# A change to a kernel

A Trainium2 kernel in raw Bass. Each change is traced through the code before it is run; then its result is given, and at the end why.

## The inputs

From the reference program:

~~~python
D_MODEL = 1024
BATCH = 1
SEQ = 512
DEPTH = 2
GRID_W = 64
CTX_LEN = 256
N_MIXERS = 2
N_HEADS = 16
HEAD_DIM = D_MODEL // N_HEADS
NA_KH = 8
NA_KW = 16
SWA_KV_HEADS = 4
SWA_GROUP = N_HEADS // SWA_KV_HEADS
SWA_WINDOW = 128
SWA_BLOCK = 128
D_FF = 4 * D_MODEL
ROPE_BASE = 10000.0
NORM_EPS = 1e-6
NEG_INF = -1e30
N_NA_LAYERS = (DEPTH + 1) // 2
N_SWA_LAYERS = DEPTH // 2
EPS = 1e-6
DA_HEADS = 8
DA_QK_DIM = 64
DA_V_DIM = 2 * DA_QK_DIM
DA_WIDTH = DA_HEADS * DA_V_DIM
Q_BLOCK = 128
ML_HEADS = 4
ML_QK_DIM = 128
ML_V_DIM = 256
ML_WIDTH = ML_HEADS * ML_V_DIM
ML_CHUNK = 128
CONV_WIDTH = 4
SG_GROUPS = 8
SG_CHUNK = 128
SG_WIDTH = 2 * D_MODEL
SG_GROUP_DIM = SG_WIDTH // SG_GROUPS
EVEN_SIZES = (
    DA_HEADS * 2 * DA_QK_DIM,
    DA_HEADS * 2 * DA_QK_DIM,
    DA_WIDTH,
    DA_WIDTH,
    2 * ML_HEADS * ML_QK_DIM,
    ML_WIDTH,
    ML_HEADS,
    ML_HEADS,
    ML_WIDTH,
    ML_WIDTH,
)
EVEN_IN = sum(EVEN_SIZES)
ODD_SIZES = (SG_WIDTH, SG_WIDTH, SG_WIDTH)
def setup_inputs(seed=0):
    out = dict(first_inputs(seed))
    for name, value in second_inputs(seed + 1).items():
        if name != "x":
            out[name + "_2"] = value
    return out
def setup_inputs(seed=0):
    import zlib
    import numpy as np
    out = dict(_drawn_inputs(seed))
    spreads = {}
    factors = {'g_mix': 8.0,
     'g_mlp': 2.837,
     'na_q_gain': 8.0,
     'na_k_gain': 8.0,
     'na_rpb': 8.0,
     'swa_q_gain': 8.0,
     'swa_k_gain': 8.0,
     'swa_sink': 8.0,
     'l0_b_igate_2': 64.0,
     'l0_conv_b_2': 28.59,
     'l0_lambda_q1_2': 18.622,
     'l0_lambda_k1_2': 3.608,
     'l0_lambda_q2_2': 3.496,
     'l0_lambda_k2_2': 200.0,
     'l1_sg_norm_g_2': 29.44,
     'l0_pre_g_2': 3.869,
     'l0_b_fgate_2': 3.567,
     'l0_da_head_g_2': 8.0,
     'l0_ml_head_g_2': 8.0,
     'l0_post_g_2': 6.79,
     'l1_pre_g_2': 4.105,
     'l1_b_spatial_2': 7.535,
     'l1_post_g_2': 7.058}
    for name, (base, spread) in spreads.items():
        noise = np.random.default_rng([zlib.crc32(name.encode()), seed]).standard_normal(out[name].shape)
        drawn = base * np.exp(spread * noise) if base else spread * noise
        out[name] = __import__('jax').numpy.asarray(drawn.astype(out[name].dtype))
    for name, factor in factors.items():
        out[name] = (out[name] * factor).astype(out[name].dtype)
    return out
~~~

## The kernel

This version passes the check below. Parts that the changes do not touch are left out, as marked.

~~~python
from contextlib import ExitStack
import numpy as np
import concourse.bass as bass
from concourse import mybir
ALU = mybir.AluOpType
ACT = mybir.ActivationFunctionType
F32 = mybir.dt.float32
F32R = mybir.dt.float32r
AX_X = mybir.AxisListType.X
P = 128
DM = 1024
KT = DM // P
LAT = 512
CTX = 256
TOK = LAT + CTX
HEADS = 16
DH = 64
PAIRS = HEADS // 2
# ... lines 19 to 53 left out
        self.sem, self.base = sem, CREDIT
    def plan(self, before=(), body=(), rounds=0, after=()):
# ... lines 56 to 60 left out
    def at(self, name, i=None, back=0):
        before, body, after = self.parts
        if name in before:
            return self.base + before.index(name) + 1
        if name in after:
            return self.base + len(before) + len(body) * self.rounds + after.index(name) + 1
        const = self.base + len(before) + body.index(name) + 1 - back * len(body)
        return i * len(body) + const
    def so_far(self, i=None):
        before, body, _ = self.parts
# ... lines 71 to 83 left out
        before, body, _ = self.parts
# ... lines 85 to 110 left out
def allocate(nc, ctx):
# ... lines 112 to 116 left out
    m.sem = sem
# ... lines 118 to 130 left out
    m.bank = ctx.enter_context(nc.psum_tensor("bank", [P, 8, 512], F32))
# ... lines 132 to 135 left out
    m.A, m.D, m.G, m.E = (Steps(sem(x)) for x in
                          ("scalar_steps", "vector_steps", "gpsimd_steps", "tensor_steps"))
# ... lines 138 to 162 left out
def prefetch_loop(sp, m, rounds, widths, last=0):
    k = len(widths)
    loads = [CHUNK] * 2 + widths[2:]
    def one_round(i, count):
        for u in range(count):
# ... lines 168 to 184 left out
        ins = eng.tensor_tensor(m.wl[:, s, w], m.raw[:, s, w], m.wh[:, s, w].bitcast(F32), ALU.subtract)
# ... lines 186 to 342 left out
        ins = eng.tensor_tensor(m.wl[:, s, w], m.raw[:, s, w], m.wh[:, s, w].bitcast(F32), ALU.subtract)
# ... lines 344 to 426 left out
def prologue(nc, m):
    A, D, E = m.A, m.D, m.E
    FIRST = 8
    with ExitStack() as ctx:
# ... lines 431 to 445 left out
        with nc.Block() as block:
# ... lines 447 to 494 left out
            def _(dve):
# ... lines 496 to 516 left out
                for n, (name, f) in enumerate((("q_na", DH ** -0.5), ("q_swa", DH ** -0.5),
# ... lines 518 to 544 left out
class Modulation:
# ... lines 546 to 553 left out
    def half(i, j):
        return (4 + 6 * i + j), 26 + 3 * i + (0, 0, 1, 2, 2, 1)[j], (0, 1, 0, 0, 1, 1)[j]
# ... lines 556 to 563 left out
        m, at = self.m, self.step
# ... lines 565 to 598 left out
def mlp_stage(nc, m, layer, tok, rstd, first, second):
# ... lines 600 to 602 left out
    with ExitStack() as ctx:
# ... lines 604 to 642 left out
        with nc.Block() as block:
            @block.sync
            def _(sp):
                if ada:
# ... lines 647 to 650 left out
                    def modulation(i, j):
                        h, chunk, part = ada.half(i, j)
# ... lines 653 to 811 left out
            def _(dve):
# ... lines 813 to 840 left out
                def modulation(i, j):
                    h, chunk, part = ada.half(i, j)
# ... lines 843 to 908 left out
class Attention:
    def __init__(self, sb, m, units, s_sb, sink=None, kn="kn", v_step="e_v"):
        self.m, self.units, self.s_sb, self.sink, self.kn, self.v_step = m, units, s_sb, sink, kn, v_step
        n = len(units)
        self.n = n
        self.per = n // len({u["head"] for u in units})
# ... lines 915 to 919 left out
        for u in range(n):
# ... lines 921 to 929 left out
            if u % self.per == self.per - 1:
                hd = u // self.per
                a += [f"yh{hd}"]
# ... lines 933 to 936 left out
    def near(self, u):
        return self.units[u]["near"]
    def max_names(self, u):
        return ([f"add{u}", f"ml{u}"] if self.near(u) else []) + [f"mc{u}", f"m{u}"] + (
            [f"mn{u}"] if self.sink is not None else [])
    def exp_names(self, u):
        return ([f"xa{u}"] if self.near(u) else []) + ([f"xs{u}"] if self.sink is not None else []) + [f"x{u}"]
    def norm_names(self, u):
        return ([f"sum{u}"] if self.near(u) else []) + [f"r{u}", f"n{u}"]
# ... lines 946 to 949 left out
    def soft(self, act, i, u):
# ... lines 951 to 954 left out
        if self.near(u):
            w = self.near(u)[1] - self.near(u)[0]
# ... lines 957 to 962 left out
    def act(self, act, i, banks, pt_copies, y_rows, yh, y_tok, between):
        m, A = self.m, self.m.A
        self.soft(act, i, 0)
        for u in range(self.n):
# ... lines 967 to 970 left out
            for dst, src in pt_copies(u, m.lin[banks.buffer(f"pt{u}")]):
# ... lines 972 to 975 left out
            if u % self.per == self.per - 1:
# ... lines 977 to 980 left out
                act.activation(yh(hd), m.lin[banks.buffer(f"y{hd}")][rows_, 0:y_tok], ACT.Copy).then_inc(
                    *A.mark(f"yh{hd}"))
    def maximum(self, dve, i, u, mask, ready):
        m, D = self.m, self.m.D
        bank, st = m.lin[2 + u % 2], self.stat[:, u, :]
# ... lines 986 to 988 left out
        near = self.near(u)
        if near:
            w = near[1] - near[0]
# ... lines 992 to 1005 left out
        elif near:
# ... lines 1007 to 1010 left out
    def normalise(self, dve, i, u):
# ... lines 1012 to 1014 left out
        w = self.near(u)[1] - self.near(u)[0] if self.near(u) else 0
# ... lines 1016 to 1026 left out
    def dve(self, dve, i, banks, mask, ready, y_rows, yh, yl, y_tok):
# ... lines 1028 to 1030 left out
        for u in range(self.n):
# ... lines 1032 to 1034 left out
            if u % self.per == self.per - 1:
                hd = u // self.per
                dve.wait_ge(m.A.sem, m.A.at(f"yh{hd}", i))
                own(dve, D, i)
                dve.tensor_tensor(yl(hd), m.lin[banks.buffer(f"y{hd}")][y_rows(hd), 0:y_tok],
                                  yh(hd).bitcast(F32), ALU.subtract).then_inc(*D.mark(f"e_y{hd}"))
    def scores(self, pe, i, u, query, keys):
# ... lines 1042 to 1045 left out
        bank, near = m.lin[2 + u % 2], self.near(u)
        if near:
            pe.matmul(bank[:, 0:near[1] - near[0]], query(u), keys(u, near[0], near[1]), start=True,
# ... lines 1049 to 1051 left out
    def pe(self, pe, i, banks, query, keys, weigh):
# ... lines 1053 to 1055 left out
        for u in range(self.n):
# ... lines 1057 to 1059 left out
            freed = banks.freed(f"pt{u}", i)
            if freed[0] is m.A.sem:
                pe.wait_ge(*freed)
            w = self.near(u)[1] - self.near(u)[0] if self.near(u) else 0
            cols = range(LAT - w, TOK, P)
            out = m.lin[banks.buffer(f"pt{u}")]
# ... lines 1066 to 1068 left out
            if u % self.per == self.per - 1:
                hd = u // self.per
                pe.wait_ge(m.A.sem, m.A.at(f"e_pt{u}", i))
                weigh(hd, m.lin[banks.buffer(f"y{hd}")]).then_inc(*m.E.mark(f"y{hd}"))
# ... lines 1073 to 1076 left out
        ins = dve.scalar_tensor_tensor(out=m.h[:, n, a:b], in0=m.lin[buffer][:, a:b],
                                       scalar=m.mod[:, layer, gate, n, w:w + 1], in1=m.h[:, n, a:b],
                                       op0=ALU.mult, op1=ALU.add)
# ... lines 1080 to 1082 left out
    def __init__(self, sem, base=0):
        self.sem, self.base = sem, base
    def at(self, n):
        return self.sem, self.base + n
class Linear:
    def __init__(self, m, banks, done, free):
        self.banks, self.done, self.free = [m.bank[:, b, :] for b in banks], done, free
        self.count = len(self.banks)
    def out(self, n):
        return self.banks[n % self.count]
    def ready(self, n):
        return self.done.at(n + 1)
    def before(self, n):
        return self.free[n % self.count].at(n // self.count)
    def read(self, n):
        return self.free[n % self.count].at(n // self.count + 1)
def na_stage(nc, m):
    A, D, E = m.A, m.D, m.E
    QK, NEAR = 3, 4
    with ExitStack() as ctx:
        sb = scratch(nc, ctx, m)
        v = sb("v", [P, 2, 6, 2 * P])
        yh, yl = sb("y_hi", [P, 4, TOK], F32R), sb("y_lo", [P, 4, TOK], F32R)
# ... lines 1106 to 1109 left out
        e = sb("e", [P, 2, LOC + CTX])
        pt = sb("pt", [P, 2, LOC + CTX])
# ... lines 1112 to 1115 left out
        after = Stats(m, (qkn[:, 0, 0, :], qkn[:, 0, 1, :]), qkn[:, 1, 0, :], m.rstd[:, :])
        def count(name):
            return Count(m.sem("na_" + name))
        chunk_in = [Count(m.first_in), count("chunk_in1")]
        chunk_hi, chunk_lo = Count(m.sem("na_chunk_hi"), -1), Count(m.sem("na_chunk_lo"), -1)
        bias_in, bias_last_in = count("bias_in"), count("bias_last_in")
        lin_done, lin_free = count("lin_done"), [count("lin_free0"), count("lin_free1")]
        squared, rstd_done, qk_done = count("squared"), count("rstd"), count("qk_normed")
        scored, turned, weighed, maxed, exped, copied, inverted, normed = (m.shared(n) for n in PER_UNIT)
        max_parts, summed = count("max_parts"), count("summed")
        y_high, set_free = count("y_high"), count("set_free")
# ... lines 1127 to 1140 left out
        for n, at in ((3, (1, 3)), (4, (7,)), (5, (9,)), (6, (12,)), (7, (14,)), (8, (17,)), (9, (19,)), (10, (22,)),
                      (11, (24,)), (12, (27,)), (13, (29,)), (14, (32, 33)), (15, (34, 36))):
# ... lines 1143 to 1162 left out
        use = {x: n for n, x in enumerate(order)}
# ... lines 1164 to 1170 left out
        def banks(G):
            return m.bank[:, 2 + 2 * (G % 3):4 + 2 * (G % 3), :]
        def half(hd):
            return slice(DH * hd, DH * hd + DH)
        WHOLE, UPPER, LOWER = slice(0, P), slice(0, DH), slice(DH, P)
# ... lines 1176 to 1186 left out
        with nc.Block() as block:
# ... lines 1188 to 1258 left out
            def _(act):
# ... lines 1260 to 1273 left out
                def rstd(i, p):
                    n = use["qk", i, summed_sq[p]]
                    act.wait_ge(*lin.ready(n))
                    act.activation(sq[:, p, :], lin.out(n), ACT.Ln, bias=m.misc[:, 0:1],
                                   scale=1.0 / DH).then_inc(lin.free[n % 2].sem)
# ... lines 1279 to 1295 left out
                def exps(G):
                    i, t = groups[G]
                    s, st = banks(G), stat[:, G % 2, :]
# ... lines 1299 to 1301 left out
                    if t < NEAR:
# ... lines 1303 to 1305 left out
                        for hd in range(2):
                            ins = act.activation(e[:, hd, LOC:LOC + CTX], s[:, hd, LOC:LOC + CTX], ACT.Exp,
                                                 bias=st[:, 4 + hd:5 + hd], accum_out=st[:, 10 + hd:11 + hd])
                    else:
                        for hd in range(2):
                            for c in range(2):
                                q = 2 * hd + c
                                ins = act.activation(e[:, hd, c * CTX:c * CTX + CTX],
                                                     s[:, hd, c * CTX:c * CTX + CTX], ACT.Exp,
                                                     bias=st[:, 4 + q:5 + q], accum_out=st[:, 8 + q:9 + q])
                    ins.then_inc(exped.sem)
                def copy(G):
# ... lines 1318 to 1321 left out
                    act.activation(pt[:, :, :], banks(G), ACT.Copy).then_inc(copied.sem)
                def high_y(G):
                    i, t = groups[G]
                    act.wait_ge(*weighed.at(G + 1))
                    if t < NEAR:
                        ins = act.activation(grid(yh[:, i % 4, 0:LAT])[:, :, 16 * t:16 * t + 16],
                                             columns_as_rows(banks(G)[:, 0, 0:P]), ACT.Copy)
                    else:
                        ins = act.activation(yh[:, i % 4, LAT:TOK], banks(G)[:, 0, 0:CTX], ACT.Copy)
                    ins.then_inc(y_high.sem)
# ... lines 1332 to 1377 left out
            def _(dve):
                def normalise_qk(i, p):
# ... lines 1380 to 1384 left out
                    else:
                        for x in range(2):
                            y, c = qk_part(i, p)[:, x, :], slice(x * CTX, x * CTX + CTX)
# ... lines 1388 to 1390 left out
                def maximum(G):
                    i, t = groups[G]
                    s, st = banks(G), stat[:, G % 2, :]
# ... lines 1394 to 1404 left out
                    dve.tensor_reduce(st[:, 2:4], s[:, :, LOC:LOC + CTX], AX_X, ALU.max, negate=True)
# ... lines 1406 to 1413 left out
                def normalise(G):
# ... lines 1415 to 1417 left out
                    if t < NEAR:
# ... lines 1419 to 1422 left out
                        for hd in range(2):
                            x = e[:, hd, local(t).start:LOC + CTX]
                            ins = dve.tensor_scalar(x, x, st[:, 12 + hd:13 + hd], None, ALU.mult)
                    else:
                        dve.reciprocal(st[:, 12:16], st[:, 8:12]).then_inc(inverted.sem)
                        dve.wait_ge(*inverted.at(G + 1))
                        for q in range(4):
                            x = e[:, q // 2, q % 2 * CTX:q % 2 * CTX + CTX]
                            ins = dve.tensor_scalar(x, x, st[:, 12 + q:13 + q], None, ALU.mult)
                    ins.then_inc(normed.sem)
                def low_y(G):
                    i, t = groups[G]
                    dve.wait_ge(*y_high.at(G + 1))
                    if t < NEAR:
                        hi, lo = (grid(y[:, i % 4, 0:LAT])[:, :, 16 * t:16 * t + 16] for y in (yh, yl))
                        o = columns_as_rows(banks(G)[:, 0, 0:P])
                    else:
                        hi, lo = (y[:, i % 4, LAT:TOK] for y in (yh, yl))
                        o = banks(G)[:, 0, 0:CTX]
                    dve.tensor_tensor(lo, o, hi.bitcast(F32), ALU.subtract).then_inc(set_free.sem)
                def gated(j, x):
# ... lines 1444 to 1446 left out
                    for u in range(3):
# ... lines 1448 to 1454 left out
                        else:
                            for k in (2 * x, 2 * x + 1):
                                ins = dve.scalar_tensor_tensor(
                                    out=m.h[:, k, LAT:TOK], in0=lin.out(n)[:, k % 2 * CTX:k % 2 * CTX + CTX],
# ... lines 1459 to 1499 left out
            def _(pe):
# ... lines 1501 to 1517 left out
                def qk(i, p):
# ... lines 1519 to 1525 left out
                    for x in ((p,) if p < 2 else (0, 1)):
                        a, b = (0, LAT) if p < 2 else (LAT, TOK)
                        o = out if p < 2 else out[:, x * CTX:x * CTX + CTX]
# ... lines 1529 to 1553 left out
                def output(j, x):
# ... lines 1555 to 1558 left out
                    pe.wait_ge(*set_free.at(G + 1))
                    w = [t[:, fill[f] % 2, :].rearrange("p (a n) -> p a n", a=2) for t in (m.wh, m.wl)]
                    for u in range(3):
                        n = use["wo", j, 3 * x + u]
                        pe.wait_ge(*lin.before(n))
                        for k in ((2 * x + u,) if u < 2 else (2 * x, 2 * x + 1)):
                            a, b = (0, LAT) if u < 2 else (LAT, TOK)
                            o = lin.out(n) if u < 2 else lin.out(n)[:, k % 2 * CTX:k % 2 * CTX + CTX]
                            for p in range(2):
                                y = (2 * j + p) % 4
                                c = slice(k * P, k * P + P)
                                ins = mm3(pe, o, w[0][:, p, c], w[1][:, p, c], yh[:, y, a:b], yl[:, y, a:b], p == 0,
                                          p == 1)
                        ins.then_inc(lin_done.sem)
                def scores(G):
                    i, t = groups[G]
                    s = banks(G)
                    if t == 0:
                        pe.wait_ge(*qk_done.at(QK * i + QK))
                    if G >= 3:
                        pe.wait_ge(*set_free.at(G - 2))
                    q, k = qkn[:, i % 2, 0, :], qkn[:, i % 2, 1, :]
                    if t < NEAR:
                        c = slice(t * P, t * P + P)
                        a, b = (GRID_H * x for x in NA_KEYS[t])
                        for o, keys in ((local(t), slice(a, b)), (slice(LOC, LOC + CTX), slice(LAT, TOK))):
                            for hd in range(2):
                                r = half(hd)
                                ins = pe.matmul(s[:, hd, o], q[r, c], k[r, keys], start=True, stop=True)
                    else:
                        for c in range(2):
                            for hd in range(2):
                                r = half(hd)
                                ins = pe.matmul(s[:, hd, c * CTX:c * CTX + CTX], q[r, LAT + c * P:LAT + c * P + P],
                                                k[r, LAT:TOK], start=True, stop=True)
                    ins.then_inc(scored.sem)
                def turn(G):
                    i, t = groups[G]
                    s = banks(G)
                    pe.wait_ge(*normed.at(G + 1))
                    for hd in range(2):
# ... lines 1600 to 1604 left out
                        else:
                            for b in range(2):
                                for c in range(2):
                                    o = (2 * b + c) * P
                                    ins = pe.transpose(s[:, hd, o:o + P],
                                                       e[:, hd, c * CTX + b * P:c * CTX + b * P + P], cst(m, "ident"))
                    ins.then_inc(turned.sem)
                def weigh(G):
                    i, t = groups[G]
                    s, vp = banks(G), v[:, i // 2 % 2, :, i % 2 * P:i % 2 * P + P]
# ... lines 1615 to 1618 left out
                    if t < NEAR:
                        blocks = [(tile, keys) for _, tile, keys in LOCAL[t]] + [(4, WHOLE), (5, WHOLE)]
                        for b, (tile, keys) in enumerate(blocks):
                            for hd in range(2):
                                r = half(hd)
                                ins = pe.matmul(s[r, 0, 0:P], vp[keys, tile, r], pt[keys, hd, b * P:b * P + P],
                                                start=(b == 0), stop=(b == 3))
                    else:
                        for b in range(2):
                            for hd in range(2):
                                r = half(hd)
                                ins = pe.matmul(s[r, 0, 0:CTX], vp[:, 4 + b, r], pt[:, hd, b * CTX:b * CTX + CTX],
# ... lines 1631 to 1689 left out
def key_loads(m, at):
    out = []
    for g in range(KV_HEADS):
        part = slice(g % 2 * DH, g % 2 * DH + DH)
# ... lines 1694 to 1696 left out
def swa_stage(nc, m, rstd_u):
    A, D, E = m.A, m.D, m.E
    TILES, PRE = 4, N_ADA + 3 * PAIRS + 32
    with ExitStack() as ctx:
        sb = scratch(nc, ctx, m)
        v = sb("v", [P, 6, KV_HEADS * DH])
        kt = sb("k_rotated", [P, KV_HEADS, TOK])
        qt = sb("q_rotated", [P, 2, 2, LAT])
        yh, yl = sb("y_hi", [P, 4, LAT], F32R), sb("y_lo", [P, 4, LAT], F32R)
# ... lines 1706 to 1708 left out
        e = sb("e", [P, 2, 3 * P + 1 + CTX])
# ... lines 1710 to 1712 left out
                     lambda k, w: m.mod[:, 1, 0, k, w:w + 1], [pt[:, n, :] for n in range(3)] + [e[:, n, 0:LAT] for n in range(2)])
        after = late_stats(m)
        def count(name):
            return Count(m.sem("swa_" + name))
        chunk_in = [count("chunk_in0"), count("chunk_in1")]
        chunk_hi, chunk_lo = count("chunk_hi"), count("chunk_lo")
        tables_in = count("tables_in")
# ... lines 1720 to 1726 stand in the diff
        lin = Linear(m, (0, 1), lin_done, lin_free)
        A.plan()
        D.plan()
        E.plan()
        m.G.plan()
        fills = [("q", 0), ("kk", 0), ("vv", 0), ("q", 1), ("q", 2), ("wo", 0), ("q", 3), ("wo", 1), ("wo", 2), ("wo", 3)]
        beside = {0: ("kk", 1), 1: ("q", 1), 2: ("q", 2), 3: ("wo", 0), 4: ("q", 3), 5: ("wo", 1), 6: ("wo", 2),
# ... lines 1734 to 1754 left out
        use = {x: n for n, x in enumerate(order)}
# ... lines 1756 to 1759 left out
        units = [(i, t) for i in range(PAIRS) for t in range(TILES)]
# ... lines 1761 to 1765 left out
        def width(f, p):
            return CTX if f[0] == "kk" and p else LAT
        def key_half(g, hd, cols):
            return kt[half(hd), g // 2 * 2 + (g % 2 ^ hd), cols]
# ... lines 1770 to 1773 left out
        def sq_of(f, p):
            return flat((v[:, 4:6, :], s_sb[:, :, :])[p]) if f == ("q", 0) else sq[:, p, 0:width(f, p)]
        def banks(G):
            return m.bank[:, 2 + 3 * (G % 2):5 + 3 * (G % 2), :]
        def half(hd):
            return slice(DH * hd, DH * hd + DH)
        def near(t):
            a, b = max(0, t - 1) * P, min(4, t + 2) * P
            return a, b, b - a, a - (t - 1) * P
        def context_scores(s, t, hd):
            return s[:, hd, CTX:LAT] if near(t)[2] == CTX else s[:, 2, hd * CTX:hd * CTX + CTX]
        with nc.Block() as block:
            @block.sync
            def _(sp):
                def load(f):
                    n, (kind, j), s = fill[f], f, slot[f]
                    if n >= 4:
                        sp.wait_ge(*chunk_lo.at(n - 3))
# ... lines 1792 to 1795 left out
                    else:
                        for g in range(KV_HEADS):
                            sp.dma_start(m.raw[:, s, g * KT * DH:(g + 1) * KT * DH],
                                         m.stream[PRE + 3 * g + 1, :, KT * P:KT * (P + DH)]).then_inc(
# ... lines 1800 to 1820 left out
            def _(act):
# ... lines 1822 to 1835 left out
                def rstd(f, p):
# ... lines 1837 to 1839 left out
                    act.activation(t, lin.out(n)[:, 0:width(f, p)], ACT.Ln, bias=m.misc[:, 0:1], scale=1.0 / DH).then_inc(
# ... lines 1841 to 1843 left out
                def spread_keys(j):
                    act.wait_ge(*roped.at(item["kk", j] + 2))
                    act.activation(kt[half(0), 2 * j + 1, :], kt[half(1), 2 * j, :], ACT.Copy)
                    act.activation(kt[half(1), 2 * j + 1, :], kt[half(0), 2 * j, :], ACT.Copy).then_inc(spread.sem)
# ... lines 1848 to 1853 left out
                def exps(G):
                    i, t = units[G]
                    s, st, w = banks(G), stat[:, G % 2, :], near(t)[2]
# ... lines 1857 to 1862 left out
                    for hd in range(2):
                        ins = act.activation(e[:, hd, 3 * P + 1:3 * P + 1 + CTX], context_scores(s, t, hd), ACT.Exp,
                                             bias=st[:, 4 + hd:5 + hd], accum_out=st[:, 10 + hd:11 + hd])
                    ins.then_inc(exped.sem)
                def copy(G):
                    i, t = units[G]
                    s, w = banks(G), near(t)[2]
# ... lines 1870 to 1872 left out
                    if w == CTX:
                        ins = act.activation(pt[:, 0:2, :], s[:, 0:2, :], ACT.Copy)
                    else:
                        act.activation(pt[:, 0:2, 0:w], s[:, 0:2, 0:w], ACT.Copy)
                        ins = act.activation(pt[:, 2, :], s[:, 2, :], ACT.Copy)
                    ins.then_inc(copied.sem)
                def high_y(G):
                    i, t = units[G]
                    act.wait_ge(*weighed.at(G + 1))
                    act.activation(yh[:, i % 4, t * P:t * P + P], banks(G)[:, 2, 0:P], ACT.Copy).then_inc(y_high.sem)
                norm.act(act, 0, KT + 2)
                square(("q", 0), 0)
                square(("q", 0), 1)
                norm.act(act, KT + 2)
                square(("kk", 0), 0)
                rstd(("q", 0), 0)
                high(("vv", 0))
                square(("kk", 0), 1)
                rstd(("q", 0), 1)
# ... lines 1892 to 1898 left out
                for G, (i, t) in enumerate(units):
                    b = beside[i]
                    copy(G)
                    if G + 1 < len(units):
# ... lines 1903 to 1925 left out
            def _(dve):
# ... lines 1927 to 1943 left out
                def maximum(G):
                    i, t = units[G]
                    s, st = banks(G), stat[:, G % 2, :]
                    a, b, w, o = near(t)
                    if G:
                        dve.wait_ge(*exped.at(G))
                    if G == 0:
                        dve.wait_ge(*roped.at(2))
                    if t == 0:
                        ins = dve.tensor_copy(s_sb[:, :, 3 * P], col(m, "sink")[:, 2 * i:2 * i + 2])
# ... lines 1954 to 1959 stand in the diff
                                                       band[:, o:o + w], 1.0, col(m, "sink")[:, h:h + 1], ALU.add,
                                                       ALU.max, st[:, hd:hd + 1])
                    ins.then_inc(max_parts.sem)
                    dve.wait_ge(*max_parts.at(G + 1))
                    dve.scalar_tensor_tensor(out=st[:, 4:6], in0=st[:, 0:2], scalar=-1.0, in1=st[:, 2:4],
                                             op0=ALU.mult, op1=ALU.min).then_inc(maxed.sem)
                def normalise(G):
                    i, t = units[G]
                    st, w = stat[:, G % 2, :], near(t)[2]
# ... lines 1969 to 1972 left out
                    dve.wait_ge(*inverted.at(G + 1))
                    for hd in range(2):
                        y = e[:, hd, 3 * P - w:3 * P + 1 + CTX]
                        ins = dve.tensor_scalar(y, y, st[:, 12 + hd:13 + hd], None, ALU.mult)
                    ins.then_inc(normed.sem)
                def low_y(G):
                    i, t = units[G]
                    q = slice(t * P, t * P + P)
                    dve.wait_ge(*y_high.at(G + 1))
                    dve.tensor_tensor(yl[:, i % 4, q], banks(G)[:, 2, 0:P], yh[:, i % 4, q].bitcast(F32),
                                      ALU.subtract).then_inc(set_free[G % 2].sem)
                def gated(j, k):
                    n = use["wo", j, k]
                    dve.wait_ge(*lin.ready(n))
                    dve.scalar_tensor_tensor(out=m.h[:, k, 0:LAT], in0=lin.out(n), scalar=m.mod[:, 1, 2, k, 0:1],
                                             in1=m.h[:, k, 0:LAT], op0=ALU.mult,
                                             op1=ALU.add).then_inc(lin.free[n % 2].sem)
                norm.dve(dve)
                dve.wait_ge(*tables_in.at(32))
# ... lines 1992 to 1997 left out
                for G, (i, t) in enumerate(units):
                    b = beside[i]
                    if G + 1 < len(units):
# ... lines 2001 to 2009 left out
                    if G + 1 < len(units):
# ... lines 2011 to 2026 left out
            def _(pe):
# ... lines 2028 to 2081 left out
                def values(p):
# ... lines 2083 to 2088 left out
                    for a in range(2):
                        o = lin.out(n)[:, a * CTX:a * CTX + CTX].rearrange("p (g n) -> p g n", g=KV_HEADS)
# ... lines 2091 to 2095 left out
                def output(j, k):
                    f = ("wo", j)
                    n = use["wo", j, k]
                    if k == 0:
                        need(f)
                        G = TILES * (2 * j + 1) + TILES - 1
                        pe.wait_ge(*set_free[G % 2].at(G // 2 + 1))
# ... lines 2103 to 2105 left out
                    for p in range(2):
                        y = (2 * j + p) % 4
                        ins = mm3(pe, lin.out(n), wh[:, p, c], wl[:, p, c], yh[:, y, :], yl[:, y, :], p == 0, p == 1)
                    ins.then_inc(lin_done.sem)
                def scores(G):
                    i, t = units[G]
                    s, g = banks(G), i // 2
                    a, b, w, _ = near(t)
                    if t == 0:
                        pe.wait_ge(*(roped.at(i % 2 + 1) if g == 0 else roped.at(item["q", g] + i % 2 + 1)))
                        if i % 4 == 0:
# ... lines 2117 to 2135 stand in the diff
                    s, w = banks(G), near(t)[2]
                    pe.wait_ge(*normed.at(G + 1))
                    for hd in range(2):
                        for b in range(w // P):
                            pe.transpose(s[:, hd, b * P:b * P + P], e[:, hd, 3 * P - w + b * P:4 * P - w + b * P],
                                         cst(m, "ident"))
                        for b in range(2):
                            ins = pe.transpose(context_scores(s, t, hd)[:, b * P:b * P + P],
                                               e[:, hd, 3 * P + 1 + b * P:4 * P + 1 + b * P], cst(m, "ident"))
                    ins.then_inc(turned.sem)
                def weigh(G):
                    i, t = units[G]
                    s, g = banks(G), i // 2
                    a, b, w, _ = near(t)
                    pe.wait_ge(*copied.at(G + 1))
                    if w == CTX and G >= 2:
                        pe.wait_ge(*set_free[G % 2].at(G // 2))
                    if G == 0:
                        pe.wait_ge(*lin.read(use["vv", 0, 1]))
                        pe.wait_ge(*lin.read(use["vv", 0, 2]))
                    n = w // P
                    for k in range(n + 2):
                        tile = a // P + k if k < n else 4 + k - n
                        for hd in range(2):
                            p = pt[:, hd, k * P:k * P + P] if k < n or w == CTX else pt[
                                :, 2, hd * CTX + (k - n) * P:hd * CTX + (k - n + 1) * P]
                            ins = pe.matmul(s[half(hd), 2, 0:P], v[:, tile, g * DH:g * DH + DH], p, start=(k == 0),
                                            stop=(k == n + 1))
                    ins.then_inc(weighed.sem)
                keep_busy(pe, m, lin.out(0), 2)
                queries_first()
                keys(0, 0)
                sums(("q", 0), 0)
                swaps(("q", 0), 0)
                keys(0, 1)
                sums(("q", 0), 1)
# ... lines 2172 to 2180 left out
                for G, (i, t) in enumerate(units):
# ... lines 2182 to 2200 left out
                    if G + 2 < len(units):
# ... lines 2202 to 2206 left out
        for name in PER_UNIT:
            m.spent(name, len(units))
# ... lines 2209 to 2215 left out
def diff_stage(nc, m, rstd_u):
    A, D, E = m.A, m.D, m.E
    H, TILES, PRE = 8, 4, N_ADA + 3 * PAIRS + 32 + 3 * KV_HEADS + 32
    m.y = m.ctx.enter_context(nc.sbuf_tensor("y_sum", [P, KT, LAT], F32))
    with ExitStack() as ctx:
# ... lines 2221 to 2228 left out
        yh, yl = sb("y_hi", [P, 4, LAT], F32R), sb("y_lo", [P, 4, LAT], F32R)
        norm = Apply(m, rstd_u, LAT, lambda k, w: col(m, "pre0")[:, k:k + 1], None,
                     [t[:, n, :] for t in (z, gate) for n in range(2)])
        def count(name):
            return Count(m.sem("diff_" + name))
        chunk_in = [count("chunk_in0"), count("chunk_in1")]
        chunk_hi, chunk_lo = count("chunk_hi"), count("chunk_lo")
        causal_in = count("causal_in")
        lin_done, lin_free = count("lin_done"), [count("lin_free0"), count("lin_free1")]
        scored, turned, weighed, maxed, exped, copied, inverted, normed = (m.shared(n) for n in PER_UNIT)
        max_parts, scaled = count("max_parts"), count("scaled")
        o_squared, rstd_done, gate_exp = count("o_squared"), count("rstd"), count("gate_exp")
        gate_add, gate_inv, gated = count("gate_add"), count("gate_inv"), count("gated")
        o_gated, o_normed, y_high, y_done = count("o_gated"), count("o_normed"), count("y_high"), count("y_done")
# ... lines 2243 to 2272 left out
        use = {x: n for n, x in enumerate(order)}
# ... lines 2274 to 2279 left out
        units = [(i, t) for i in range(H) for t in range(TILES)]
        def used(n):
            return lin_done.at(last_use[fills[n][0]](fills[n][1]) + 1)
        def banks(G):
            return m.bank[:, 2 + 2 * (G % 2):4 + 2 * (G % 2), :]
        def o_bank(i):
            return m.bank[:, 6 + i % 2, :]
        def half(c):
            return slice(DH * c, DH * c + DH)
        with nc.Block() as block:
# ... lines 2290 to 2323 left out
            def _(act):
# ... lines 2325 to 2330 left out
                def query(i):
                    n = use["q", i]
                    act.wait_ge(*lin.ready(n))
                    act.activation(qk[:, i % 2, 0, :], lin.out(n), ACT.Copy, scale=DH ** -0.5).then_inc(
# ... lines 2335 to 2351 left out
                def exps(G):
                    i, t = units[G]
# ... lines 2354 to 2361 left out
                def copy(G):
                    i, t = units[G]
# ... lines 2364 to 2366 left out
                    act.activation(pt[:, 0:(t + 1) * P], banks(G)[:, 0, 0:(t + 1) * P], ACT.Copy).then_inc(copied.sem)
# ... lines 2368 to 2380 left out
                def high_y(i):
                    act.wait_ge(*o_normed.at(i + 1))
                    act.activation(yh[:, i % 4, :], o[:, :], ACT.Copy).then_inc(y_high.sem)
# ... lines 2384 to 2397 left out
                for G, (i, t) in enumerate(units):
# ... lines 2399 to 2402 left out
                    if G + 1 < len(units):
# ... lines 2404 to 2452 left out
            def _(dve):
                def maximum(G):
                    i, t = units[G]
                    s, st, w = banks(G), stat[:, G % 2, :], (t + 1) * P
# ... lines 2457 to 2465 left out
                def combine(G):
                    i, t = units[G]
# ... lines 2468 to 2493 left out
                def low_y(i):
                    dve.wait_ge(*y_high.at(i + 1))
                    dve.tensor_tensor(yl[:, i % 4, :], o[:, :], yh[:, i % 4, :].bitcast(F32),
# ... lines 2497 to 2509 left out
                for G, (i, t) in enumerate(units):
# ... lines 2511 to 2516 left out
                    if G + 1 < len(units):
# ... lines 2518 to 2549 left out
            def _(pe):
# ... lines 2551 to 2606 left out
                def output(j, k):
# ... lines 2608 to 2613 left out
                    for h in range(2):
                        y = (2 * j + h) % 4
                        ins = mm3(pe, lin.out(n), wh[:, h, k, :], wl[:, h, k, :], yh[:, y, :], yl[:, y, :], h == 0,
                                  h == 1)
                    ins.then_inc(lin_done.sem)
                def scores(G):
                    i, t = units[G]
                    s, w = banks(G), (t + 1) * P
# ... lines 2622 to 2624 left out
                    for c in range(2):
                        r = half(c)
# ... lines 2627 to 2629 left out
                def turn(G):
                    i, t = units[G]
                    pe.wait_ge(*normed.at(G + 1))
                    for b in range(t + 1):
                        ins = pe.transpose(banks(G)[:, 0, b * P:b * P + P], e[:, 0, b * P:b * P + P], cst(m, "ident"))
                    ins.then_inc(turned.sem)
                def weigh(G):
                    i, t = units[G]
# ... lines 2638 to 2653 left out
                for G, (i, t) in enumerate(units):
# ... lines 2655 to 2691 left out
                    if G + 2 < len(units):
# ... lines 2693 to 2700 left out
        for name in PER_UNIT:
            m.spent(name, len(units))
# ... lines 2703 to 2707 left out
def mlstm_stage(nc, m, loaded):
    A, D, E = m.A, m.D, m.E
    H, NC, PRE = 4, LAT // P, N_ADA + 3 * PAIRS + 32 + 3 * KV_HEADS + 32 + 24
    with ExitStack() as ctx:
# ... lines 2712 to 2734 left out
        yh, yl = ([t[:, 4 * n:4 * n + 4, LAT:TOK] for n in range(2)] for t in (m.uh, m.ul))
        wg_h, wg_l = yh[0], yl[0]
        hm4 = hm[:, :, :].rearrange("p j (a n) -> p (j a) n", a=2)
        def count(name):
            return Count(m.sem("ml_" + name))
# ... lines 2740 to 2743 left out
        squared, rstd_done, z_exp, y_done, y_high = (m.shared(n) for n in ("squared", "rooted", "z_act", "y_done", "y_high"))
        conv, qk_exp, qk_add, qk_inv, qk_done = (count(n) for n in ("conv", "qk_exp", "qk_add", "qk_inv", "qk_done"))
        o_add, o_inv, z_add, z_inv = (count(n) for n in ("o_add", "o_inv", "z_add", "z_inv"))
        dm_done, den_max, den_inv, o_den = (count(n) for n in ("dm_done", "den_max", "den_inv", "o_den"))
        qk_log, o_log, z_log = count("qk_log"), count("o_log"), count("z_log")
        y_gated, y_normed = count("y_gated"), count("y_normed")
# ... lines 2750 to 2778 left out
        use = {y: n for n, y in enumerate(order)}
# ... lines 2780 to 2786 left out
        with nc.Block() as block:
# ... lines 2788 to 2810 left out
            def _(act):
# ... lines 2812 to 2884 left out
                def high_y(i):
# ... lines 2886 to 2888 left out
                    act.activation(yh[i % 2], hm4, ACT.Copy).then_inc(y_high.sem)
# ... lines 2890 to 2961 left out
            def _(dve):
# ... lines 2963 to 3071 left out
                def low_y(i):
                    dve.wait_ge(*y_high.at(i + 1))
                    dve.tensor_tensor(yl[i % 2], hm4, yh[i % 2].bitcast(F32), ALU.subtract).then_inc(y_done.sem)
# ... lines 3075 to 3193 left out
            def _(pe):
# ... lines 3195 to 3293 left out
                def project_out(i, tiles=range(KT)):
# ... lines 3295 to 3297 left out
                    for k in tiles:
                        n, c = use["wo", i, k], slice(k * P, k * P + P)
                        pe.wait_ge(*lin.before(n))
                        for a in range(2):
                            r = slice(2 * a, 2 * a + 2)
                            ins = mm3(pe, lin.out(n), wh[:, a, c], wl[:, a, c], yh[i % 2][:, r, :], yl[i % 2][:, r, :], a == 0,
# ... lines 3304 to 3352 left out
        for name, n in (("small", 48), ("squared", H), ("rooted", H), ("z_act", 2 * H), ("y_done", H), ("y_high", H)):
# ... lines 3354 to 3356 left out
def odd_stage(nc, m, post0, first_fills, out):
    NC, G, GD, PRE = LAT // P, 8, 256, N_ADA + 3 * PAIRS + 32 + 3 * KV_HEADS + 32 + 24 + 20
    with ExitStack() as ctx:
# ... lines 3360 to 3369 left out
        yh, yl = ([t[:, 4 * n:4 * n + 4, LAT:TOK] for n in range(2)] for t in (m.uh, m.ul))
        y4 = y[:, :, :].rearrange("p j (a n) -> p (j a) n", a=2)
        post1 = late_stats(m)
        def count(name):
            return Count(m.sem("odd_" + name))
# ... lines 3375 to 3377 left out
        squared, rooted, z_act, y_done, y_high = (m.shared(n) for n in ("squared", "rooted", "z_act", "y_done", "y_high"))
        post_y, post_h, high_u, low_u, staged_done, gated, y_low = (
            count(n) for n in ("post_y", "post_h", "high_u", "low_u", "staged", "gated", "y_low"))
# ... lines 3381 to 3395 left out
        use = {x: n for n, x in enumerate(order)}
# ... lines 3397 to 3405 left out
        with nc.Block() as block:
# ... lines 3407 to 3440 left out
            def _(act):
# ... lines 3442 to 3489 left out
                for i in range(G):
# ... lines 3491 to 3501 left out
                    act.activation(yh[i % 2], y4, ACT.Copy).then_inc(y_high.sem)
# ... lines 3503 to 3511 left out
            def _(dve):
# ... lines 3513 to 3596 left out
                def low(i):
                    dve.wait_ge(*y_high.at(i + 1))
                    dve.tensor_tensor(yl[i % 2], y4, yh[i % 2].bitcast(F32), ALU.subtract).then_inc(y_low.sem)
# ... lines 3600 to 3630 left out
            def _(pe):
# ... lines 3632 to 3702 left out
                def project_out(i):
# ... lines 3704 to 3706 left out
                    for k in range(KT):
                        n, c = use["wo", i, k], slice(k * P, k * P + P)
                        pe.wait_ge(*lin.before(n))
                        for a in range(2):
                            r = slice(2 * a, 2 * a + 2)
                            ins = mm3(pe, lin.out(n), wh[:, a, c], wl[:, a, c], yh[i % 2][:, r, :], yl[i % 2][:, r, :], a == 0,
# ... lines 3713 to 3755 left out
def weight_stream(x):
# ... lines 3757 to 3774 left out
    for g in range(KV_HEADS):
        a, b, kv = 4 * DH * g, 4 * DH * (g + 1), DM + DH * g
        out.append(columns(w, [(a, b)]))
        out.append(np.concatenate([columns(w, [(kv, kv + DH), (kv, kv + DH)]),
                                   columns(w, [(kv + KV_HEADS * DH, kv + KV_HEADS * DH + DH)])], axis=1))
# ... lines 3780 to 3829 left out
def constants():
    p = np.arange(P)
    ident = np.eye(P)
    halves = (p[:, None] // DH == p[None, :] // DH)
# ... lines 3834 to 3839 left out
    where = np.where((p % DH // 32)[:, None] == 0, (t // GRID_W)[None, :], (t % GRID_W)[None, :])
# ... lines 3841 to 3857 left out
    both = np.concatenate([full[:, :, 1:15], full[:, :, 0:14]], axis=1)
# ... lines 3859 to 3866 left out
    for at, cols in ((0, w[:, 0:4]), (32, w[:, 4:8])):
# ... lines 3868 to 3880 left out
    ins = [nc.dram_tensor(n, a.shape, mybir.dt.from_np(a.dtype), kind="ExternalInput").ap()
           for n, a in arrays.items()]
# ... lines 3883 to 3887 left out
~~~

## The check

Each version is built for the chip and then run in the instruction-level simulator with its race detector on. The run must end, and the outputs must be finite and agree with the reference within bounds. A version can fail by a data race, a semaphore race, a deadlock, NaN or inf, wrong values, a read of memory that it has not written, or a refusal by the build. The simulator fills memory that was never written with NaN and refuses most reads of bytes that still belong to an earlier tile.

## Change 1, to the kernel above

~~~diff
--- before.py
+++ after.py
@@ -1720,7 +1720,7 @@
         lin_done, lin_free = count("lin_done"), [count("lin_free0"), count("lin_free1")]
         squared, rstd_done = count("squared"), count("rstd")
         by_sin, by_cos, added, roped = count("by_sin"), count("by_cos"), count("added"), count("roped")
-        first_ctx, spread = count("first_ctx"), count("spread")
+        first_ctx, last_near, spread = count("first_ctx"), count("last_near"), count("spread")
         scored, turned, weighed, maxed, exped, copied, inverted, normed = (m.shared(n) for n in PER_UNIT)
         max_parts, summed = count("max_parts"), count("summed")
         y_high, set_free = count("y_high"), [count("set_free0"), count("set_free1")]
@@ -1954,6 +1954,8 @@
                     dve.wait_ge(*scored.at(G + 1))
                     c = s[:, 0:2, CTX:LAT] if w == CTX else s[:, 2, :].rearrange("p (h n) -> p h n", h=2)
                     dve.tensor_reduce(st[:, 2:4], c, AX_X, ALU.max, negate=True)
+                    if w != CTX:
+                        dve.wait_ge(*last_near.at(2 * i + (t == 2) + 1))
                     for hd in range(2):
                         h = 2 * i + hd
                         ins = dve.tensor_tensor_reduce(s_sb[:, hd, 3 * P - w:3 * P], s[:, hd, 0:w],
@@ -2117,19 +2119,22 @@
                             pe.wait_ge(*spread.at(i // 4 + 1))
                     q, c = qt[:, g % 2, i % 2, :], slice(t * P, t * P + P)
                     A_, B_ = half(0), half(1)
-                    pe.matmul(s[:, 0, 0:w], q[A_, c], key_half(g, 0, slice(a, b)), start=True, stop=True)
-                    pe.matmul(s[:, 1, 0:w], q[B_, c], key_half(g, 1, slice(a, b)), start=True, stop=True)
                     if w == CTX:
+                        pe.matmul(s[:, 0, 0:w], q[A_, c], key_half(g, 0, slice(a, b)), start=True, stop=True)
+                        pe.matmul(s[:, 1, 0:w], q[B_, c], key_half(g, 1, slice(a, b)), start=True, stop=True)
                         pe.matmul(context_scores(s, t, 0), q[A_, c], key_half(g, 0, slice(LAT, TOK)), start=True, stop=True)
                         pe.matmul(context_scores(s, t, 1), q[B_, c], key_half(g, 1, slice(LAT, TOK)), start=True,
                                   stop=True).then_inc(scored.sem)
                     else:
+                        pe.matmul(s[:, 0, 0:w], q[A_, c], key_half(g, 0, slice(a, b)), start=True, stop=True)
+                        pe.matmul(context_scores(s, t, 1), q[B_, c], key_half(g, 1, slice(LAT, TOK)), start=True,
+                                  stop=True).then_inc(first_ctx.sem)
+                        pe.matmul(s[:, 1, 0:w], q[B_, c], key_half(g, 1, slice(a, b)), start=True,
+                                  stop=True).then_inc(last_near.sem)
+                        pe.wait_ge(*first_ctx.at(2 * i + (t == 2) + 1))
                         if G >= 2:
                             pe.wait_ge(*set_free[G % 2].at(G // 2))
                         pe.matmul(context_scores(s, t, 0), q[A_, c], key_half(g, 0, slice(LAT, TOK)), start=True,
-                                  stop=True).then_inc(first_ctx.sem)
-                        pe.wait_ge(*first_ctx.at(2 * i + (t == 2) + 1))
-                        pe.matmul(context_scores(s, t, 1), q[B_, c], key_half(g, 1, slice(LAT, TOK)), start=True,
                                   stop=True).then_inc(scored.sem)
                 def turn(G):
                     i, t = units[G]
~~~

### Trace

1. The diff, hunk by hunk.
   - Hunk 1 adds a count `last_near`, semaphore "swa_last_near".
   - Hunk 2, in `maximum(G)`: for `w != CTX`, a DVE wait on `last_near` between the context `tensor_reduce` and the near `tensor_tensor_reduce` pair.
   - Hunk 3, in `scores(G)`: the `w == CTX` branch keeps its four matmuls. The other branch becomes near head 0, context head 1 (`first_ctx`), near head 1 (`last_near`), wait `first_ctx`, wait `set_free`, context head 0 (`scored`). Context head 1 used to be last.

2. Shapes and banks. `near(t)` gives t=0: (0,256), w=256; t=1: (0,384), w=384; t=2: (128,512), w=384; t=3: (256,512), w=256. The changed branch therefore runs for t=1 and t=2 only. `banks(G)` is banks 2-4 for even G and 5-7 for odd G. There near head 0 is in bank 0 of the set, near head 1 in bank 1, and both contexts in bank 2 of the set: columns 0:256 and 256:512. Each output fits one 2 KiB bank.

3. Do the new counts match? `last_near` rises once per changed unit. For i=0: t=1 waits for 1, t=2 waits for 2. For i=3: t=1 waits for 7, t=2 for 8. For i=7, t=2 waits for 16, and 8 × 2 = 16 increments exist. `first_ctx` keeps the same arithmetic. Each wait stands after its own increment's issue on PE, or on another engine. These counts close.

4. Can DVE read near scores too early? `dve.wait_ge(*scored.at(G + 1))` precedes the reduce. `scored` now sits on context head 0, the last matmul issued; the Trainium skill's tensor-engine page says matmuls complete in program order. Near head 1 additionally has `last_near`. Both near heads are covered.

5. Do different row tiles meet in one bank within the unit? Context head 1 uses rows 64-127 and context head 0 rows 0-63, both into bank 2 of the set. `pe.wait_ge(*first_ctx.at(2 * i + (t == 2) + 1))` still separates them. Near head 0 (rows 0-63, bank 0) and near head 1 (rows 64-127, bank 1) do not share a bank. Each has `start=True` and is a single matmul, so a cleared bit destroys no open partial sum. That closes the tile pairing.

6. Who else uses bank 2 of the set when context head 1 is issued? `weigh(G)` writes `s[half(hd), 2, 0:P]`. Then ACT `high_y(G)` reads `banks(G)[:, 2, 0:P]`, and DVE `low_y(G)` reads the same and increments `set_free[G % 2]`. The guard for reuse is `pe.wait_ge(*set_free[G % 2].at(G // 2))`.
   - G=1: no earlier user, nothing to wait for.
   - G=2 (i=0, t=2): the set is banks 2-4, last used by G=0. `set_free[0]` must reach 1. Now context head 1 writes bank 4, columns 256:512, before that wait.
   - G=5 (i=1, t=1): set 5-7, previous user G=3; `set_free[1]` must reach 2; context head 1 again goes first.
   - G=30 (i=7, t=2): previous user G=28, needs `set_free[0]` at 15; same.

7. Can `scores(G+2)` be running before `weigh(G)`, leaving no reader yet? Its own later wait needs `low_y(G)`, which needs `weighed` from `weigh(G)` on the same PE queue, so `weigh(G)` is earlier. The call in the loop stands under `if G + 2 < len(units)`. After `weigh(0)` PE can run near head 0 and then context head 1 while ACT is starting `high_y(0)` and DVE `low_y(0)`.

8. Do disjoint columns save it? The readers use 0:128, the writer 256:512, so no bytes overlap. The Trainium skill's PSUM page says a TensorE write and a ScalarE or VectorE read in one bank and quadrant collide even at disjoint columns. Here all 128 partitions, hence all quadrants, are shared in bank 4. The reads may return wrong data.

9. Could another wait order it? Inside `scores(2)` the waits for t=2 are none before context head 1: `roped` and `spread` apply only at t=0. `wo` output waits for `set_free` only at k=0 of a few jobs. The PE loop lines around the call are left out, so an incidental wait on a later DVE step cannot be excluded; no printed line supplies one.

10. Remaining places. Turn and copy of unit G use banks 0 and 1 before `weigh(G)` through `copied`, so near writes of G+2 into banks 0 and 1 stay ordered. No wait is circular: `set_free` for G-2 depends on nothing in `scores(G)`. Semaphore allocation is left out; one more name is a small growth.

11. Weighing: counts, completion and row-tile separation hold. The fault is context head 1's write ahead of `set_free`, unordered with `high_y(G-2)` and `low_y(G-2)` in the same PSUM bank, first possible at G=2. The forecast is a data race of the bank-conflict kind. The remaining doubt is the hidden loop order.

Verdict before the run: it fails with a data race (chance of passing: 10 in 100).

### Result

The version failed with a data race.

~~~text
PsumBankConflict: PSUM bank conflict (core 0): Activation READ(bank) and the earlier PE WRITE(bank) both use PSUM bank 4, partitions 0-31, and nothing orders them: the earlier instruction is PE instruction #6250 and engine Activation is only synchronized with PE instructions through #6248.
Prior Instruction I-10280 :  PE Matmult out=[dt.float32@bank_set+2304:[[4096, 128], [1, 256]]] in=[dt.float32@k_rotated_4_set+197888:[[3072, 64], [1, 256]], dt.float32@q_rotated_4_set+131328:[[2048, 64], [1, 128]]] start_tensor_calc=True stop_tensor_calc=True tile_size=(64, 128) tile_position=(64, 0)  update:S[swa_first_ctx]++1
Current Instruction I-8703 : ACT Activation wait:S[late_weighed]>=41 out=[dt.float32r@y_hi_4_set:[[2048, 128], [1, 128]]] in=[dt.float32@bank_set+2048:[[4096, 128], [1, 128]], 0, 1, 0] func=ActivationFunctionType.Copy  update:S[swa_y_high]++1
~~~

## Trying a fix

Step 6 found it: PE #6250 is `scores(2)`'s context head 1, bank 4 from column 256; the ACT read at `late_weighed` 41 is `high_y(0)`. Step 8 explains why disjoint columns do not help. The `set_free` wait must precede the branch's first bank-2-of-set write.

~~~diff
--- before.py
+++ after.py
@@ -2128,4 +2128,6 @@
                     else:
                         pe.matmul(s[:, 0, 0:w], q[A_, c], key_half(g, 0, slice(a, b)), start=True, stop=True)
+                        if G >= 2:
+                            pe.wait_ge(*set_free[G % 2].at(G // 2))
                         pe.matmul(context_scores(s, t, 1), q[B_, c], key_half(g, 1, slice(LAT, TOK)), start=True,
                                   stop=True).then_inc(first_ctx.sem)
@@ -2133,6 +2135,4 @@
                                   stop=True).then_inc(last_near.sem)
                         pe.wait_ge(*first_ctx.at(2 * i + (t == 2) + 1))
-                        if G >= 2:
-                            pe.wait_ge(*set_free[G % 2].at(G // 2))
                         pe.matmul(context_scores(s, t, 0), q[A_, c], key_half(g, 0, slice(LAT, TOK)), start=True,
                                   stop=True).then_inc(scored.sem)
~~~

Both context writes now follow `low_y(G-2)`, which itself follows `high_y(G-2)`. The near writes use the other two banks, already released through `copied`. No count changes, and `scored` needed the same `set_free` value before, so no circular wait appears. The `first_ctx` wait still parts the two row tiles. The remaining risk is a fault in the new order that the first message hid, perhaps around `last_near`. Chance of passing: 90 in 100.

The patched version passed the check.

The run confirms that no wait ran in a circle and that `last_near` hid no second fault; the patched version was not run on a chip. The patch cures the fault and keeps the matmul order. It gives up both early issues: near head 1, whose bank needs no such wait, also stands behind `set_free` now. No other printed place needs mending.

## Why change 1 failed

The deciding rule comes from the message and the Trainium skill's PSUM page: bank and quadrant count, not bytes. A wait for `weigh` orders PE only up to `weigh`, not a matmul issued after it. Before the change, `set_free` was awaited ahead of both context matmuls. By that page a chip is harmed when the accesses overlap in time: `PSUM_COLLISION` and wrong reads.

The trace in hindsight. Steps 6 to 8 decided it and hold. The message names `high_y`; the pairing with `low_y` is not reported, but `set_free` comes from `low_y`, so the one wait covers both readers.

Step 9 left the hidden PE loop lines open. The failing run settles that nothing there orders this pair. Step 10's unprinted semaphore allocation did not stop the build, and its finding that no wait is circular held in the patched version as well.

The patched version does not have the fault: both context matmuls of a changed unit follow the wait for G-2's readers.

To carry over. When matmuls are reordered around a wait that frees a PSUM bank, list every matmul now ahead of the wait and check its bank and quadrants against the ScalarE and VectorE reads and writes by the bank's previous user that no other wait orders before it, even where the columns are disjoint.
